# A change to a kernel

A Trainium2 kernel in raw Bass. Each change is traced through the code before it is run; then its result is given, and at the end why.

## The inputs

From the reference program:

~~~python
D_MODEL = 1024
BATCH = 1
SEQ = 256
DEPTH = 2
N_MIXERS = 2
N_POOL_LAYERS = (DEPTH + 1) // 2
N_MOBA_LAYERS = DEPTH // 2
POOL_WINDOWS = (2, 4, 8, 16)
N_POOL_GROUPS = len(POOL_WINDOWS)
POOL_GROUP = D_MODEL // N_POOL_GROUPS
HEAD_DIM = 64
N_HEADS = D_MODEL // HEAD_DIM
MOBA_BLOCK = 256
MOBA_TOPK = 3
Q_CHUNK = 128
NUM_BUCKETS = 32
MAX_DISTANCE = 1024
D_FF = 4 * D_MODEL
EPS = 1e-6
DEPTH_2 = 1
D_CONV = 1024
CONV_K = 31
D_RNN = 1280
LRU_HEADS = 16
LRU_BLOCK = D_RNN // LRU_HEADS
LRU_CONV_K = 4
LRU_C = 8.0
D_FF_2 = ((int(math.ceil(8 * D_MODEL / 3)) + 255) // 256) * 256
IN_SPLITS = (2 * D_CONV, D_RNN, D_RNN, D_MODEL, D_MODEL)
D_IN = sum(IN_SPLITS)
_drawn_inputs = setup_inputs
def setup_inputs(seed=0):
    out = dict(first_inputs(seed))
    for name, value in second_inputs(seed + 1).items():
        if name != "x":
            out[name + "_2"] = value
    return out
def setup_inputs(seed=0):
    import zlib
    import numpy as np
    out = dict(_drawn_inputs(seed))
    spreads = {}
    factors = {'norm_mix': 7.384,
     'norm_mlp': 3.835,
     'pool_scale': 3.608,
     'norm1_g_2': 4.959,
     'b_in_2': 3.388,
     'conv_dw_b_2': 12.495,
     'conv_ln_g_2': 142.965,
     'conv_ln_b_2': 132.477,
     'conv_b_out_2': 92.867,
     'lru_conv_b_2': 12.586,
     'lru_ba_2': 55.546,
     'lru_bx_2': 46.045,
     'norm2_g_2': 17.816,
     'norm_f_g_2': 23.239}
    for name, (base, spread) in spreads.items():
        noise = np.random.default_rng([zlib.crc32(name.encode()), seed]).standard_normal(out[name].shape)
        drawn = base * np.exp(spread * noise) if base else spread * noise
        out[name] = __import__('jax').numpy.asarray(drawn.astype(out[name].dtype))
    for name, factor in factors.items():
        out[name] = (out[name] * factor).astype(out[name].dtype)
    return out
~~~

## The kernel

This version passes the check below. Parts that the changes do not touch are left out, as marked.

~~~python
from contextlib import ExitStack, contextmanager
import math
import numpy as np
import concourse.bass as bass
from concourse import mybir
ALU = mybir.AluOpType
ACT = mybir.ActivationFunctionType
AX = mybir.AxisListType
F32 = mybir.dt.float32
F32R = mybir.dt.float32r
P = 128
SEQ = 256
D = 1024
DC = D // P
FFC = 4 * D // P
RC = 1280 // P
# ... lines 17 to 20 left out
TAPS, RTAPS = 31, 4
UT = 8
PAIR = 2 * UT * P
RAW = 4
HL = 4
LINE, HALF = 128, 16
ROW = 288
HI_LEAD = 4
LO_LEAD = 3
PHASES = [("pool", 2, 8), ("up0", 32, 32), ("down0", 32, 8), ("qkv", 24, 24), ("o", 8, 8),
          ("up1", 32, 32), ("down1", 32, 8), ("glu", 16, 16), ("rx", 10, 10), ("rg", 10, 10),
          ("gates", 8, 20), ("gb", 8, 8), ("ga", 8, 8), ("lru", 10, 8), ("conv", 8, 8),
          ("mix", 8, 8), ("ffn", 44, 44), ("w2", 22, 8)]
GLU_SPLIT = 8
WHOLE = ("rg", "gb", "ga", "lru")
# ... lines 36 to 45 stand in the diff
        units, tiles = units + u, tiles + t
        if name in ACT_READS:
            by_scalar += t
        else:
            by_vector += GLU_SPLIT if name == "glu" else t
    return units
N_UNITS = _phases()
N_PAIRS = N_UNITS // 2
def splits(u):
    return u + 1 - sum(n <= u for n in NATIVE)
def count_of(name, i, j):
    if isinstance(i, int):
        return splits(U0[name] + 8 * i + j)
    return 8 * i + splits(U0[name] + j)
SC1, SH1, G1, SC2, SH2, G2 = range(6)
# ... lines 61 to 65 left out
LRU_TILES, LAST_TILES = second_half(RC), second_half(F2C)
# ... lines 67 to 71 left out
def _columns():
    at = 0
    for name, k in (("c", DC), ("b_mod", 96), ("norm_mix", 16), ("norm_mlp", 16), ("pool_scale", 8),
                    ("norm_final", 8), ("norm1", 8), ("norm2", 8), ("norm_f", 8), ("b_in", 52),
                    ("dw_w", TAPS * DC), ("dw_b", DC), ("ln_g", DC), ("ln_b", DC), ("cb", DC),
                    ("rw", RTAPS * RC), ("rb", RC), ("ba", RC), ("bx", RC), ("lam", RC)):
# ... lines 78 to 81 left out
def gate_tiles():
    return [sorted({r // P for h in range(m * P // 80, (m * P + P - 1) // 80 + 1)
                    for r in range(80 * h, 80 * h + 80)}) for m in range(RC)]
# ... lines 85 to 96 left out
TAPS_AT = {"glu": [0, 0, 0, 0, 1, 1, 1, 1] + 5 * [7] + 3 * [4],
# ... lines 98 to 105 left out
ROWS = 4
# ... lines 107 to 110 left out
ROW_COUNT = [ROWS if g is None else len(kinds) for kinds, g in BATCHES]
MOD_AT = {("up0", 12): HEAD, ("up0", 20): HEAD + 1, ("up0", 28): HEAD + 2}
COLS_AT = {("up0", 14): HEAD, ("up0", 22): HEAD + 1, ("up0", 30): HEAD + 2}
def rows_before(b):
    return sum(ROW_COUNT[:b])
def rows_of(b):
    kinds, g = BATCHES[b]
    return [(kinds, p) for p in range(ROWS)] if g is None else [(8 * kind, g) for kind in kinds]
DOTS = [(base, p) for p in range(4) for base in (8 * G2, 48 + 8 * SC1, 48 + 8 * SH1)] + [(48 + 8 * G2, p) for p in range(4)]
DOTS_AT = {("down0", 8 * p + at): 3 * p + n for p in range(4) for n, at in enumerate((1, 2, 5))}
DOTS_AT.update({("down1", 8 * p): 12 + p for p in range(4)})
# ... lines 122 to 127 left out
def build(nc, weights, w_mod, w_dots, c_row, x_in, vectors, rel_bias, buckets, inv_count, identity, out):
    scratch = nc.dram_tensor("bias_by_distance", [HEADS, 384], F32, kind="Internal").ap()
    with ExitStack() as ctx:
        def sb(name, shape, dt=F32, where=ctx):
            return where.enter_context(nc.sbuf_tensor(name, shape, dt))
        def sem(name):
            return ctx.enter_context(nc.semaphore(name))
        def half_line(name, where=ctx):
            where.enter_context(nc.sbuf_tensor(f"{name}_half_line", [P, HALF], F32, align_bytes=LINE))
        raw = sb("raw", [P, RAW, PAIR])
        w_hi = ctx.enter_context(nc.sbuf_tensor("w_hi", [P, HL, UT * P], F32R, align_bytes=LINE))
        w_lo = sb("w_lo", [P, HL, UT * P], F32R)
        x = sb("x", [P, DC, SEQ])
        half_line("xg_lo")
        xg_lo = sb("xg_lo", [P, DC, ROW], F32R)
        with ExitStack() as part:
            half_line("xg_hi", part)
            xg_hi = sb("xg_hi", [P, DC, ROW], F32R, part)
# ... lines 146 to 159 left out
        acc = sb("acc", [P, SEQ])
        acc2 = sb("acc2", [P, SEQ])
        sq = sb("sq", [P, 2, SEQ])
        ab = sb("ab", [P, 2, SEQ + 2])
        sp = sb("sp", [P, 8, RC])
# ... lines 165 to 206 left out
        with ExitStack() as part:
            RXW = SEQ + RTAPS - 1
            UW = SEQ + TAPS - 1
            rx = sb("rx", [P, RC, RXW], F32, part)
            with ExitStack() as inner:
                half_line("act", inner)
                act_hi = sb("act_hi", [P, RC, SEQ], F32R, inner)
                act_lo = sb("act_lo", [P, RC, SEQ], F32R, inner)
            a2 = sb("a2", [P, RC, SEQ], F32, part)
            sb("behind_a2", [P, RC * SEQ + 2 * HALF], F32, part)
            u = sb("u", [P, DC, UW], F32, part)
            y = sb("y", [P, DC, SEQ], F32, part)
            grg = sb("grg", [P, RC, SEQ], F32, part)
            rt = sb("rt", [P, RC, SEQ], F32, part)
            ig = sb("ig", [P, RC, SEQ], F32, part)
            av = sb("av", [P, RC, SEQ], F32, part)
# ... lines 223 to 230 left out
        four = [ctx.enter_context(nc.psum_tensor(f"bank{b}", [P, 512], F32)) for b in range(4)]
        s_banks = ctx.enter_context(nc.psum_tensor("s_banks", [P, 2, 512], F32))
        banks = four + [s_banks[:, e, :] for e in range(2)] + [ctx.enter_context(nc.psum_tensor(f"bank{b}", [P, 512], F32)) for b in (6, 7)]
        row_banks, col_bank, pool_bank, stat_bank = (banks[4], banks[6]), banks[5], banks[7], banks[6]
        v_bank, t_banks, o_bank = banks[6], (banks[7], banks[6]), banks[3]
# ... lines 236 to 238 left out
        pe_units = sem("pe_units")
        tile_read = sem("tile_read")
# ... lines 241 to 266 left out
        acc_done = sem("acc_done")
        acc2_done = sem("acc2_done")
        xg_hi_done = sem("xg_hi_done")
        xg_lo_done = sem("xg_lo_done")
# ... lines 271 to 293 left out
        act_lo_done = sem("act_lo_done")
# ... lines 295 to 305 left out
        ln_sq, ln_silu, ln_hi, ln_lo = sem("ln_sq"), sem("ln_silu"), sem("ln_hi"), sem("ln_lo")
# ... lines 307 to 311 left out
            return vec[:, VEC[name] + k:VEC[name] + k + n]
        def loop_units(eng, name, step, end=None):
            n = PHASES[[p[0] for p in PHASES].index(name)][1] if end is None else end
            full = n // 8
            if full > 1:
                with eng.Fori(0, full) as i:
                    for j in range(8):
                        step(i, j)
                tail = range(8 * full, n)
            else:
                tail = range(n)
            for v in tail:
                step(v // 8, v % 8)
        def out_bank(name, v):
# ... lines 326 to 332 stand in the diff
                return (banks[5], banks[7], banks[4])[v - 4]
            if name == "lru" and 4 <= v < 7:
                return (banks[4], banks[5], banks[7])[v - 4]
            return banks[(B0[name] + v) % 4]
        def freed(name, v):
            v -= 4
            if v < 0:
                at = [p[0] for p in PHASES].index(name) - 1
                name = PHASES[at][0]
                v += PHASES[at][2]
            if name == "glu" and v >= GLU_SPLIT:
                return u_done, v // 2 + 1
            if name in ACT_READS:
                return act_read, A0[name] + v + 1
            return tile_read, T0[name] + v + 1
        def one(i, k=1):
            return bass.ds(i, k) if not isinstance(i, int) else slice(i, i + k)
# ... lines 350 to 356 left out
        def _(sp):
# ... lines 358 to 369 left out
            def pair(p, s, base=0):
                if not isinstance(p, int):
                    sp.wait_ge(lo_done, 2 * (p - RAW) + 2 - base)
                elif p >= RAW and 2 * (p - RAW) in NATIVE:
                    sp.wait_ge(pe_units, 2 * (p - RAW) + 2)
                elif p >= RAW:
# ... lines 376 to 402 left out
            for p in range(3, U0["qkv"] // 2):
# ... lines 404 to 412 left out
            p0 = U0["qkv"] // 2
            for n in range(12):
                pair_and_pieces(p0 + n)
                if n == 3:
                    sp.wait_ge(pe_units, U0["qkv"])
# ... lines 418 to 423 left out
            loops = (U0["glu"] // 2 - p0) // RAW
            with sp.Fori(0, loops) as i:
# ... lines 426 to 431 left out
            with sp.Fori(0, (N_PAIRS - p0) // RAW) as i:
# ... lines 433 to 439 left out
        def _(pool):
# ... lines 441 to 448 left out
            pool.wait_ge(pe_units, U0["glu"])
# ... lines 450 to 452 left out
        def _(pe):
            def product(dst, slot, s, r_hi, r_lo, start, stop, w=(w_hi, w_lo)):
                by_high(dst, slot, s, r_hi, r_lo, start, w)
                return by_low(dst, slot, s, r_hi, stop, w)
            def by_high(dst, slot, s, r_hi, r_lo, start, w=(w_hi, w_lo)):
                hi = w[0][:, slot, s * P:(s + 1) * P]
                pe.matmul(dst, hi, r_hi, start=start, stop=False, skip_group_check=True)
                pe.matmul(dst, hi, r_lo, start=False, stop=False, skip_group_check=True)
            def by_low(dst, slot, s, r_hi, stop, w=(w_hi, w_lo)):
                lo = w[1][:, slot, s * P:(s + 1) * P]
                return pe.matmul(dst, lo, r_hi, start=False, stop=stop, skip_group_check=True)
            def high_ready(name, i, j):
                pe.wait_ge(hi_done, count_of(name, i, j))
            def low_ready(name, i, j):
                pe.wait_ge(lo_done, count_of(name, i, j))
            def unit_ready(name, i, j):
                high_ready(name, i, j)
                low_ready(name, i, j)
            def row(b, r):
                if r == 0 and b == 1:
                    pe.wait_ge(var_done, 1)
                elif r == 0 and b:
# ... lines 475 to 478 left out
                for k in range(DC):
                    c = k % 4
                    mm = pe.matmul(row_bank[32 * c:32 * c + 32, 0:SEQ], cz[:, k, 31 - r:63 - r],
                                   mod_raw[:, n % SLOTS, SEQ * k:SEQ * (k + 1)], start=r == 0 and k < 4,
                                   stop=r == ROW_COUNT[b] - 1 and k >= 4, tile_position=(0, 32 * c), skip_group_check=True)
                mm.then_inc(mod_rows, 1)
# ... lines 485 to 487 left out
            def cols(b):
# ... lines 489 to 491 left out
                for half in range(2):
                    mm = pe.matmul(col_bank[:, ROWS * half:ROWS * half + ROWS], mod_row[:, b % 2, half * P:(half + 1) * P],
                                   pick[:], start=True, stop=True)
                mm.then_inc(mod_cols, 1)
# ... lines 496 to 500 left out
            def stats(ready, src, at=0, dst=stat_bank):
                pe.wait_ge(*ready)
                pe.matmul(dst[:, at:at + SEQ], ones[:], src[:], start=True, stop=True).then_inc(stat_mm, 1)
            pe.wait_ge(consts, 8)
            pe.wait_ge(c_act, 1)
            def pool_group(g):
                unit_ready("pool", 0, g // 2)
                pe.wait_ge(pool_in, g + 1)
                if g:
                    pe.wait_ge(tile_read, 2 * g)
                for m in (2 * g, 2 * g + 1):
                    for kk in range(2):
                        mm = product(pool_bank[:, SEQ * (m % 2):SEQ * (m % 2 + 1)], g // 2, 2 * (m % 4) + kk, pool_hi[:, 2 * g + kk, :],
                                     pool_lo[:, 2 * g + kk, :], kk == 0, kk == 1, (pool_w_hi, pool_w_lo))
                mm.then_inc(pool_mm, 1)
            def early(g, units=range(4)):
                pe.wait_ge(shift_done, g + 1)
                for j in units:
                    unit_ready("up0", 0, j)
                    for k in (2 * g, 2 * g + 1):
                        pe.wait_ge(xg_lo_done, k + 1)
                        mm = product(out_bank("up0", j)[:, 0:SEQ + 2], (U0["up0"] + j) % HL, k, xg_hi[:, k, 0:SEQ + 2],
                                     xg_lo[:, k, 0:SEQ + 2], k == 0, k == DC - 1)
                    if j == 0 and g in (0, 2):
                        mm.then_inc(pe_units, 1)
                    if g == 3:
                        mm.then_inc(pe_units, 1)
                        if j == 1:
                            stats((acc_done, 8), acc)
            row(0, 0)
            stats((stat_in, 1), acc)
# ... lines 532 to 534 left out
            pe.matmul(banks[0][0:HEADS, 0:384], rbx[:], bkt[:], start=True, stop=True).then_inc(bias_mm, 1)
# ... lines 536 to 554 left out
            pe.wait_ge(bias_cp, 1)
            early(0, (0, 1))
            row(5, 1)
            cols(5)
            pool_group(3)
            row(6, 0)
            early(1, (0, 1))
            row(6, 1)
            cols(6)
            early(0, (2, 3))
            row(7, 0)
            early(1, (2, 3))
            row(7, 1)
            early(2, (0,))
# ... lines 569 to 576 stand in the diff
                    pe.wait_ge(*((mod_read, HEAD), (tile_read, T0["up0"]), (mod_copied, HEAD))[j - 4])
                elif name in ("rx", "conv", "mix") or name == "glu" and 8 * i + j >= 4:
# ... lines 579 to 588 stand in the diff
                    mm = by_low(dst[:, 0:n], (U0[name] + j) % HL, k, r_hi[:, k, 0:n], k == DC - 1)
                mm.then_inc(pe_units, 1)
            def down(name, i, j):
                high_ready(name, i, j)
# ... lines 593 to 599 stand in the diff
                        pe.wait_ge(hid_lo_done, base + k + 1)
                    by_high(dst[:, 0:SEQ], (U0[name] + j) % HL, s, hid_hi[:, k, :], hid_lo[:, k, :], k == 0)
                low_ready(name, i, j)
                for s in range(UT):
                    k = 8 * (j % 4) + s
                    mm = by_low(dst[:, 0:SEQ], (U0[name] + j) % HL, s, hid_hi[:, k, :], k == FFC - 1)
                mm.then_inc(pe_units, 1)
# ... lines 607 to 631 stand in the diff
                            step(i, j)
            up_phase("up0")
            first_down("down0")
            def scores(a):
                pe.wait_ge(qkv_done, 3 * a + 2)
                if a:
                    pe.wait_ge(logit_done, a)
                else:
                    pe.wait_ge(mod_read, len(BATCHES))
                heads = [slice(64 * e, 64 * e + 64) for e in range(2)]
                for e, r in enumerate(heads):
                    pe.matmul(s_banks[:, e, 0:128], qT[r, a % 2, 0:128], kT[r, a % 2, 0:128], start=True, stop=True)
                for e, r in enumerate(heads):
                    mm = pe.matmul(s_banks[:, e, 128:384], qT[r, a % 2, 128:256], kT[r, a % 2, :], start=True, stop=True)
                mm.then_inc(score_done, 1)
# ... lines 647 to 654 left out
            def turn(a):
# ... lines 656 to 658 left out
                for e in range(2):
                    if e == 1:
                        pe.wait_ge(vt_copied, a + 1)
                    for b in range(3):
                        mm = pe.transpose(t_banks[e][:, b * P:(b + 1) * P], probn[:, e, b * P:(b + 1) * P], ident[:])
                    mm.then_inc(pt_done, 1)
            def weigh(a):
                pe.wait_ge(pt_copied, 2 * a + 2)
                if a:
                    pe.wait_ge(o_lo_done, a)
                for e in range(2):
                    dst = o_bank[64 * e:64 * e + 64, :]
                    pe.matmul(dst[:, 0:256], vtok[:, a % 2, 64 * e:64 * e + 64], pT[:, e, 0:256], start=True, stop=False,
                              skip_group_check=True)
                    mm = pe.matmul(dst[:, 128:256], vtok[:, a % 2, 128 + 64 * e:192 + 64 * e], pT[:, e, 256:384],
                                   start=False, stop=True, skip_group_check=True)
                mm.then_inc(pv_done, 1)
            def o_part(j, chunks):
                unit_ready("o", 0, j)
                pe.wait_ge(tile_read, T0["o"] + max(0, j - 3))
                for k in chunks:
                    pe.wait_ge(o_lo_done, k + 1)
# ... lines 681 to 692 stand in the diff
                if a >= 0:
                    scores(a)
                if a >= 1:
                    weigh(a - 1)
                qkv_unit(3 * j + 1)
                if a >= 0:
                    values(a)
                qkv_unit(3 * j + 2)
                if a >= 0:
                    turn(a)
            scores(DC - 1)
            weigh(DC - 2)
            o_part(0, range(0, 6))
            values(DC - 1)
            o_part(1, range(0, 6))
            o_part(2, range(0, 6))
            turn(DC - 1)
            for j in range(3):
                o_part(j, (6,))
            weigh(DC - 1)
            for j in range(8):
                o_part(j, (7,) if j < 3 else range(DC))
            up_phase("up1")
            first_down("down1")
            def native(name, v, src):
                at = U0[name] + v
                slot = (at // 2) % RAW
                pe.wait_ge(landed[slot], 16 * (at // 8 + 1))
                pe.wait_ge(*freed(name, v))
                for k in range(DC):
# ... lines 723 to 739 stand in the diff
                native("rg", v, h32)
            g = 0
            for n, (m, which, k, start, stop) in enumerate(GATES):
                w, s = GATE_AT[n]
                if s == 0:
                    unit_ready("gates", 0, w)
                if start:
                    pe.wait_ge(act_lo_done, max(gate_tiles()[m]) + 1)
                    pe.wait_ge(*freed("gates", g))
                mm = product(out_bank("gates", g)[:, 0:SEQ], (U0["gates"] + w) % HL, s, act_hi[:, k, :], act_lo[:, k, :],
                             start, stop)
                g += stop
                if n == len(GATES) - 1 or GATE_AT[n + 1][1] == 0:
                    mm.then_inc(pe_units, 1)
# ... lines 754 to 757 left out
            def lru(v):
                at, q = U0["lru"] + v, v % 5
                slot = (at // 2) % RAW
                pe.wait_ge(landed[slot], 16 * (at // 8 + 1))
                if v < 5:
                    pe.wait_ge(hb_done, q + 1)
                for s in range(UT):
                    m, k = (s % 4, 2 * q + s // 4) if v < 5 else LRU_TILES[UT * q + s]
                    if k == 0 and (m < 4 or m == 7):
                        pe.wait_ge(*freed("lru", m))
                    mm = pe.matmul(out_bank("lru", m)[:, 0:SEQ], raw[:, slot, ((at % 2) * UT + s) * P:((at % 2) * UT + s + 1) * P],
                                   rt[:, k, :], start=k == 0, stop=k == RC - 1, skip_group_check=True)
                mm.then_inc(pe_units, 1)
            def halves(name, v, per, r_hi, r_lo, ready):
                h, r = v // per, v % per
                high_ready(name, v // 8, v % 8)
                for s in range(UT):
                    k, m = 2 * r + s // 4, 4 * h + s % 4
# ... lines 776 to 782 stand in the diff
                    k, m = 2 * r + s // 4, 4 * h + s % 4
                    mm = by_low(out_bank(name, m)[:, 0:SEQ], (U0[name] + v) % HL, s, r_hi[:, k, :], k == 2 * per - 1)
                mm.then_inc(pe_units, 1)
            for v in range(10):
                lru(v)
                if v == 0:
# ... lines 789 to 802 stand in the diff
            for j in range(4):
                whole("ffn", 5, j, xg_hi, xg_lo, SEQ)
            for v in range(11):
                halves("w2", v, 11, f_hi, f_lo, (f_lo_done, 0))
            for v in range(11, 22):
                high_ready("w2", 0, v)
                for s in range(UT):
                    m, k = LAST_TILES[UT * (v - 11) + s]
                    by_high(banks[m][:, 0:SEQ], (U0["w2"] + v) % HL, s, f_hi[:, k, :], f_lo[:, k, :], k == 0)
                low_ready("w2", 0, v)
                for s in range(UT):
                    m, k = LAST_TILES[UT * (v - 11) + s]
                    mm = by_low(banks[m][:, 0:SEQ], (U0["w2"] + v) % HL, s, f_hi[:, k, :], k == F2C - 1)
                mm.then_inc(pe_units, 1)
            stats((acc_done, 53), acc, dst=banks[0])
        @block.scalar
        def _(act):
            def split(name, i, j):
                at = U0[name] + j + HI_LEAD
                if isinstance(i, int) and (8 * i + at >= N_UNITS or 8 * i + at in NATIVE):
                    return
                slot = (at // 2) % RAW
                act.wait_ge(landed[slot], 16 * i + 16 * (at // 8 + 1))
                if not isinstance(i, int) or 8 * i + at >= U0["up0"] + HL:
                    act.wait_ge(pe_units, 8 * i + at - HL + 1)
                act.activation(pool_w_hi[:, at, :] if name == "pool" and at < 2 else w_hi[:, at % HL, :], raw[:, slot, (at % 2) * UT * P:(at % 2 + 1) * UT * P],
# ... lines 829 to 835 left out
            def mod_work(name, v):
                if (name, v) in MOD_AT:
                    mod_copy(MOD_AT[name, v])
                if (name, v) == ("up0", 16):
# ... lines 840 to 850 left out
            act.activation(sp[:, 0, :], col("lam", 0, RC), ACT.Abs).then_inc(c_act, 1)
# ... lines 852 to 860 left out
            def high_square(g, b):
                act.wait_ge(gain_done, b + 1)
                for m in (2 * g, 2 * g + 1):
                    act.wait_ge(tile_read, m + 1)
                    act.activation(xg_hi[:, m, 0:SEQ], x[:, m, :], ACT.Copy, scale=gain[:, 1, m:m + 1]).then_inc(xg_hi_done, 1)
                for m in (2 * g, 2 * g + 1):
                    if m >= 2:
                        act.wait_ge(acc_done, m - 1)
# ... lines 869 to 892 left out
            def res_square(name, n, i, j, gains, m_end=None):
                m = 2 * i + j
                act.wait_ge(tile_read, 2 * i + (T0[name] + j + 1))
                if name == "down0":
                    act.wait_ge(gain_done, HEAD + 1 + m // 2)
                if gains is not None:
                    act.activation(chunk(xg_hi, m), chunk(x, m), ACT.Copy, scale=gains(m)).then_inc(xg_hi_done, 1)
                if name == "down1":
# ... lines 901 to 904 left out
            def col_at(name, m):
                return vec[:, bass.ds(m + VEC[name], 1)] if not isinstance(m, int) else col(name, m)
            def gain_at(n):
                return lambda m: gain[:, n, one(m)]
            def up(name, i, j):
                act.wait_ge(tile_read, 8 * i + (T0[name] + j + 1))
                base = 0 if name == "up0" else 32
# ... lines 912 to 914 left out
                if isinstance(i, int):
                    mod_work(name, 8 * i + j)
                if name == "up1" or 8 * i + j >= 7:
                    split(name, i, j)
                elif 8 * i + j in (0, 2, 4):
                    split(name, 0, 4 + j // 2)
            def up_phase(name, n):
                unrolled = 32 if name == "up0" else 16
                for v in range(unrolled):
                    if v == 0:
                        root(n)
                        if name == "up0":
# ... lines 927 to 929 left out
                if name == "up1":
                    act.preload_act_table(ACT.Relu)
                    with act.Fori(2, 4) as i:
                        for j in range(8):
                            up(name, i, j)
            def down(name, i, j, n, gains):
                if j % 4 == 3:
                    res_square(name, n, i, j // 4, gains)
                if name == "down0":
                    mod_work(name, 8 * i + j)
                split(name, i, j)
            up_phase("up0", 2)
            for v in range(32):
                down("down0", v // 8, v % 8, 1, gain_at(2))
# ... lines 944 to 957 left out
            def projected(j, part):
                v = 3 * j + part
                act.wait_ge(tile_read, T0["qkv"] + v + 1)
# ... lines 961 to 968 left out
                split("qkv", v // 8, v % 8)
# ... lines 970 to 992 left out
            up_phase("up1", 4)
            loop_units(act, "down1", lambda i, j: down("down1", i, j, 3, lambda m: gain1[:, one(m)]))
            def activate(name, n, k, dst, func, b):
                act.wait_ge(tile_read, T0[name] + n + 1)
                act.activation(dst, ab[:, n % 2, 0:SEQ], func, bias=col("b_in", b)).then_inc(z_done, 1)
            def activate_psum(name, n, dst, func, b):
                act.wait_ge(pe_units, U0[name] + n + 1)
                act.activation(dst, out_bank(name, n)[:, 0:SEQ], func, bias=col("b_in", b)).then_inc(act_read, 1)
            def xb_high(m):
                act.wait_ge(xb_done, m + 1)
                act.activation(act_hi[:, m, :], rx[:, m, RTAPS - 1:], ACT.Copy).then_inc(act_hi_done, 1)
# ... lines 1004 to 1011 left out
            for v in range(16):
# ... lines 1013 to 1019 left out
                if v % 2 == 1:
                    if m >= 2:
                        act.wait_ge(u_done, m - 1)
                    if v < GLU_SPLIT:
                        act.wait_ge(tile_read, T0["glu"] + v + 1)
                        src = ab[:, 1, 0:SEQ]
                    else:
                        act.wait_ge(pe_units, U0["glu"] + v + 1)
                        src = out_bank("glu", v)[:, 0:SEQ]
                    act.activation(sq[:, m % 2, :], src, ACT.Sigmoid, bias=col("b_in", v)).then_inc(z_done, 1)
                elif m >= 1:
                    first_tap(m - 1)
                split("glu", v // 8, v % 8)
            for v in range(10):
# ... lines 1034 to 1036 left out
                for m in range(RC):
# ... lines 1038 to 1042 left out
            act.wait_ge(pe_units, U0["rg"])
            act.activation(h32b[:, :, 0:SEQ], h32[:], ACT.Copy).then_inc(h32_moved, 1)
            for v in range(10, 20):
                for m in range(RC):
# ... lines 1047 to 1053 left out
            for v in range(GATE_UNITS):
                while g < 20 and GATE_DONE[g] == v:
                    m, which = g // 2, g % 2
                    act.wait_ge(pe_units, U0["gates"] + v + 1)
                    act.activation((rt, ig)[which][:, m, :], out_bank("gates", g)[:, 0:SEQ], ACT.Sigmoid,
# ... lines 1059 to 1061 left out
            act.wait_ge(act_read, A0["gates"] + 20)
            for m in range(RC):
                act.activation(av[:, m, :], rt[:, m, :], ACT.Exp, scale=sp[:, 6, m:m + 1]).then_inc(decay_done, 1)
            act.wait_ge(decay_done, RC)
            act.wait_ge(pe_units, U0["gb"])
            act.activation(a2[:], av[:], ACT.Square)
            for m in range(RC):
# ... lines 1069 to 1077 left out
            def ln_activate(m):
                act.activation(y[:, m, :], y[:, m, :], ACT.Silu, bias=col("ln_b", m), scale=col("ln_g", m)).then_inc(ln_silu, 1)
                act.wait_ge(ln_silu, m + 1)
                act.activation(xg_hi[:, m, 0:SEQ], y[:, m, :], ACT.Copy).then_inc(ln_hi, 1)
# ... lines 1082 to 1094 left out
            for m in range(8):
                split("conv", 0, m)
                act.wait_ge(m_done, m + 1)
                act.activation(act_hi[:, m, :], sga[:, m, :], ACT.Copy).then_inc(act_hi_done, 1)
            for m in range(8):
                res_square("mix", 4, 0, m, lambda m: col("norm2", m))
                split("mix", 0, m)
            def ffn(i, j):
                if j % 2 == 0:
                    act.wait_ge(tile_read, 8 * i + (T0["ffn"] + j + 1))
                    act.activation(sq[:, (j // 2) % 2, :], ab[:, 0, 0:SEQ], ACT.Silu).then_inc(f_silu, 1)
                split("ffn", i, j)
            for j in range(8):
                if j == 0:
                    root(8)
                ffn(0, j)
            act.preload_act_table(ACT.Silu)
            with act.Fori(1, 5) as i:
                for j in range(8):
                    ffn(i, j)
            for j in range(4):
                ffn(5, j)
            for v in range(22):
                for m in W2_DONE.get(v, ()):
                    res_square("w2", 5, 0, m, None)
                split("w2", v // 8, v % 8)
            root(9)
        @block.vector
        def _(ve):
# ... lines 1124 to 1128 left out
            def split(name, i, j):
                at = U0[name] + j + LO_LEAD
                if isinstance(i, int) and (8 * i + at >= N_UNITS or 8 * i + at in NATIVE):
                    return
                slot = (at // 2) % RAW
                ve.wait_ge(hi_done, count_of(name, i, j + LO_LEAD))
                hi, lo = (pool_w_hi[:, at, :], pool_w_lo[:, at, :]) if name == "pool" and at < 2 else (w_hi[:, at % HL, :], w_lo[:, at % HL, :])
                ve.tensor_tensor(lo, raw[:, slot, (at % 2) * UT * P:(at % 2 + 1) * UT * P], hi.bitcast(F32), ALU.subtract).then_inc(lo_done, 1)
            def rsqrt(n, dst, first=True):
# ... lines 1138 to 1141 left out
                link(ve.tensor_tensor(dst, newt[:, 1, :], newt[:, 0, :], ALU.mult))
# ... lines 1143 to 1145 left out
            def norm(n, nv, dst, src=stat_bank):
                variance(n, nv, src)
                rsqrt(nv, dst)
# ... lines 1149 to 1204 left out
            ve.tensor_reduce(acc[:], over_chunks(h_pad[:, :, 16:]), AX.X, ALU.add).then_inc(stat_in, 1)
# ... lines 1206 to 1219 left out
            def pool_means(g):
# ... lines 1221 to 1223 left out
                sums = [s2[:, c, :], s4[:, 2 * g - 2:2 * g, :], s8[:, 2 * g - 4:2 * g - 2, :], s16[:, 0:2, :]][:g + 1]
# ... lines 1225 to 1235 left out
            def pool_residual(g):
                ve.wait_ge(pool_mm, g + 1)
                for m in (2 * g, 2 * g + 1):
                    ve.scalar_tensor_tensor(x[:, m, :], pool_bank[:, SEQ * (m % 2):SEQ * (m % 2 + 1)], gate0[:, m:m + 1], x[:, m, :],
                                            ALU.mult, ALU.add).then_inc(tile_read, 1)
            def operand(g, b):
# ... lines 1242 to 1247 left out
                for m in (2 * g, 2 * g + 1):
                    ve.wait_ge(xg_hi_done, m + 1)
                    ve.scalar_tensor_tensor(xg_lo[:, m, 0:SEQ], x[:, m, :], gain[:, 1, m:m + 1], xg_hi[:, m, 0:SEQ].bitcast(F32),
                                            ALU.mult, ALU.subtract).then_inc(xg_lo_done, 1)
                for m in (2 * g, 2 * g + 1):
                    ve.wait_ge(sq_done, m + 1)
                    if m:
                        ve.wait_ge(acc_done, m)
                        ve.tensor_tensor(acc[:], acc[:], sq[:, m % 2, :], ALU.add).then_inc(acc_done, 1)
                    else:
                        ve.tensor_copy(acc[:], sq[:, 0, :]).then_inc(acc_done, 1)
# ... lines 1259 to 1264 left out
            ve.tensor_copy(bydist[:], banks[0][0:HEADS, 0:384]).then_inc(bias_cp, 1)
# ... lines 1266 to 1290 left out
            def evict(name, i, j):
                ve.wait_ge(pe_units, 8 * i + (U0[name] + j + 1))
                src = out_bank(name, 8 * i + j if name == "up0" else j)
                ve.tensor_tensor(ab[:, j % 2, :], src[:, 0:SEQ + 2], rstd[:], ALU.mult).then_inc(tile_read, 1)
# ... lines 1295 to 1325 left out
            def up_phase(name, n):
# ... lines 1327 to 1332 left out
                unrolled = 32 if name == "up0" else 16
# ... lines 1334 to 1339 left out
            def clear(n, two=False):
                ve.memset(acc[:], 0.0).then_inc(acc_done, 1)
                if two:
                    ve.memset(acc2[:], 0.0).then_inc(acc2_done, 1)
            def residual(name, i, j, gate):
                m = 2 * i + j
                dst, src = chunk(x, m), out_bank(name, j)[:, 0:SEQ]
                if gate is None:
                    ve.tensor_tensor(dst, src, dst, ALU.add).then_inc(tile_read, 1)
                else:
                    g = modv[:, gate + m:gate + m + 1] if isinstance(m, int) else modv[:, bass.ds(m + gate, 1)]
                    ve.scalar_tensor_tensor(dst, src, g, dst, ALU.mult, ALU.add).then_inc(tile_read, 1)
            def finish(name, n, i, j, gains):
                m = 2 * i + j
                if gains is not None:
                    ve.wait_ge(xg_hi_done, 2 * i + (8 * n + j + 1))
                    src = xg_hi[:, one(m), 0:SEQ].rearrange("p a n -> p (a n)")
                    dst = xg_lo[:, one(m), 0:SEQ].rearrange("p a n -> p (a n)")
                    ve.scalar_tensor_tensor(dst, chunk(x, m), gains(m), src.bitcast(F32), ALU.mult, ALU.subtract)\
                        .then_inc(xg_lo_done, 1)
                ve.wait_ge(sq_done, 2 * i + (8 * n + j + 1))
                ve.wait_ge(acc_done, 2 * i + (9 * n + j))
                if name == "down1":
                    ve.wait_ge(acc2_done, 2 * i + (j + 1))
                    ve.tensor_tensor(acc2[:], acc2[:], sq[:, 1, :], ALU.add).then_inc(acc2_done, 1)
                ve.tensor_tensor(acc[:], acc[:], sq[:, 0 if name == "down1" else j % 2, :], ALU.add).then_inc(acc_done, 1)
            def down(name, n, i, j, gate, gains):
                mod_work(name, 8 * i + j)
                if name == "down1" and 8 * i + j == 2:
                    softplus()
                if j % 4 < 3:
                    split(name, i, j)
                else:
                    ve.wait_ge(pe_units, 8 * i + (U0[name] + j + 1))
                    residual(name, i, j // 4, gate)
                    split(name, i, j)
                    finish(name, n, i, j // 4, gains)
# ... lines 1377 to 1406 left out
            def projected(j, part):
                v = 3 * j + part
                ve.wait_ge(pe_units, U0["qkv"] + v + 1)
                if v >= 2:
                    ve.wait_ge(qkv_done, v - 1)
                ve.tensor_tensor(ab[:, v % 2, :], out_bank("qkv", v)[:, 0:SEQ + 2], rstd[:], ALU.mult).then_inc(tile_read, 1)
# ... lines 1413 to 1435 left out
            for j in range(8):
                ve.wait_ge(pe_units, U0["o"] + j + 1)
# ... lines 1438 to 1446 left out
            def scaled(name, v, w=SEQ):
                ve.wait_ge(pe_units, U0[name] + v + 1)
                ve.tensor_tensor(ab[:, v % 2, 0:SEQ], out_bank(name, v)[:, 0:SEQ], rstd[:, 0:SEQ], ALU.mult).then_inc(tile_read, 1)
# ... lines 1450 to 1456 left out
            def low(n, m, src, ready):
                ve.wait_ge(*ready)
                ve.wait_ge(act_hi_done, n + 1)
                ve.tensor_tensor(act_lo[:, m, :], src, act_hi[:, m, :].bitcast(F32), ALU.subtract).then_inc(act_lo_done, 1)
# ... lines 1461 to 1476 left out
            for v in range(16):
# ... lines 1478 to 1485 left out
                if v == 8:
                    ve.tensor_copy(var[:], acc2[:]).then_inc(var_done, 1)
# ... lines 1488 to 1505 left out
                more_taps(TAPS_AT["glu"][v])
# ... lines 1507 to 1527 left out
            for v in range(16):
                if v == 0:
                    ve.wait_ge(act_read, A0["gates"] + 20)
                    link(ve.tensor_tensor(ig[:], ig[:], rx[:, :, RTAPS - 1:], ALU.mult))
                if v == MULT_AT:
                    ve.wait_ge(decay_done, 2 * RC)
# ... lines 1534 to 1541 left out
            def layernorm_steps(v):
                if v == 0:
                    ve.wait_ge(tap_done, LAST_TAPS)
                    ve.tensor_reduce(acc2[:], over_chunks(y[:]), AX.X, ALU.add).then_inc(stat_in, 1)
# ... lines 1546 to 1553 left out
                if v == 2:
                    ve.wait_ge(ln_sq, 1)
                    ve.tensor_reduce(acc2[:], over_chunks(u[:, :, 0:SEQ]), AX.X, ALU.add).then_inc(stat_in, 1)
# ... lines 1557 to 1560 left out
            for v in range(10):
# ... lines 1562 to 1565 left out
                for m in {5: (0, 1, 2, 3), 7: (4,), 8: (5,), 9: (6, 7)}.get(v, ()):
                    ve.wait_ge(pe_units, U0["lru"] + (5 if m < 4 else LRU_UNIT[m] + 1))
                    if m == 0:
                        ve.wait_ge(act_read, A0["ga"] + 8)
                    ve.tensor_tensor(sgb[:, m, :], out_bank("lru", m)[:, 0:SEQ], sgb[:, m, :], ALU.mult).then_inc(tile_read, 1)
                layernorm_steps(v)
                if 5 < v:
                    for m in (2 * v - 12, 2 * v - 11):
                        ve.wait_ge(ln_hi, m + 1)
                        ve.tensor_tensor(xg_lo[:, m, 0:SEQ], y[:, m, :], xg_hi[:, m, 0:SEQ].bitcast(F32), ALU.subtract).then_inc(ln_lo, 1)
            for m in range(8):
                ve.wait_ge(pe_units, U0["conv"] + m + 1)
                ve.scalar_tensor_tensor(sga[:, m, :], out_bank("conv", m)[:, 0:SEQ], col("cb", m), sga[:, m, :], ALU.add,
                                        ALU.mult).then_inc(tile_read, 1)
# ... lines 1580 to 1582 left out
                ve.wait_ge(tile_read, T0["conv"] + m + 1)
# ... lines 1584 to 1586 left out
            for m in range(8):
                ve.wait_ge(pe_units, U0["mix"] + m + 1)
# ... lines 1589 to 1593 left out
            def ffn(i, j):
                t = 8 * i + (T0["ffn"] + j + 1)
                ve.wait_ge(pe_units, 8 * i + (U0["ffn"] + j + 1))
                ve.tensor_tensor(ab[:, j % 2, 0:SEQ], out_bank("ffn", j)[:, 0:SEQ], rstd[:, 0:SEQ], ALU.mult).then_inc(tile_read, 1)
                split("ffn", i, j)
                if j % 2 == 1:
                    m, b = 4 * i + j // 2, (j // 2) % 2
                    ve.wait_ge(tile_read, t)
# ... lines 1602 to 1616 left out
            for v in range(22):
                split("w2", v // 8, v % 8)
                for m in W2_DONE.get(v, ()):
                    ve.wait_ge(pe_units, U0["w2"] + (11 if m < 4 else LAST_UNIT[m] + 1))
# ... lines 1621 to 1644 left out
def stream(inputs):
    units = []
# ... lines 1647 to 1742 left out
~~~

## The check

Each version is built for the chip and then run in the instruction-level simulator with its race detector on. The run must end, and the outputs must be finite and agree with the reference within bounds. A version can fail by a data race, a semaphore race, a deadlock, NaN or inf, wrong values, a read of memory that it has not written, or a refusal by the build. The simulator fills memory that was never written with NaN and refuses most reads of bytes that still belong to an earlier tile.

## Change 1, to the kernel above

~~~diff
--- before.py
+++ after.py
@@ -36,10 +36,11 @@
 ACT_READS = ("rg", "gates", "gb", "ga")
 U0, B0, T0, A0, NATIVE = {}, {}, {}, {}, set()
 def _phases():
-    units = tiles = by_vector = by_scalar = 0
+    units = tiles = by_vector = by_scalar = turned = 0
     for name, u, t in PHASES:
-        U0[name], B0[name], T0[name], A0[name] = units, tiles, by_vector, by_scalar
+        U0[name], B0[name], T0[name], A0[name] = units, tiles + turned, by_vector, by_scalar
         if name == "glu":
+            B0[name], turned = tiles + 2, 2
             NATIVE.update(range(units + GLU_SPLIT, units + u))
         if name in WHOLE:
             NATIVE.update(range(units, units + u))
@@ -326,7 +327,7 @@
             if name in ("down0", "down1"):
                 return banks[v % 2]
             if name == "qkv":
-                return banks[v % 3]
+                return banks[(v + 2) % 3]
             if name == "w2":
                 return banks[v]
             if name == "up0" and v in (4, 5, 6):
@@ -569,8 +570,7 @@
             cols(7)
             early(2, (1, 2, 3))
             early(3)
-            def whole(name, i, j, r_hi, r_lo, n, ready=None):
-                high_ready(name, i, j)
+            def bank_free(name, i, j):
                 if name == "qkv":
                     pe.wait_ge(tile_read, T0[name] + 8 * i + j - 2)
                 elif name == "up0" and i == 0 and j in (4, 5, 6):
@@ -579,10 +579,29 @@
                     pe.wait_ge(*freed(name, 8 * i + j))
                 else:
                     pe.wait_ge(tile_read, 8 * i + (T0[name] + j - 3))
+            def first_two(name, r_hi, r_lo, n, ready):
+                early_chunks = DC - 2
+                for part in (range(0, early_chunks), range(early_chunks, DC)):
+                    for j in range(2):
+                        dst, slot = out_bank(name, j), (U0[name] + j) % HL
+                        if part[0] == 0:
+                            high_ready(name, 0, j)
+                            bank_free(name, 0, j)
+                        for k in part:
+                            if j == 0:
+                                pe.wait_ge(ready[0], ready[1] + k + 1)
+                            by_high(dst[:, 0:n], slot, k, r_hi[:, k, 0:n], r_lo[:, k, 0:n], k == 0)
+                        if part[0] == 0:
+                            low_ready(name, 0, j)
+                        for k in part:
+                            mm = by_low(dst[:, 0:n], slot, k, r_hi[:, k, 0:n], k == DC - 1)
+                        if part[-1] == DC - 1:
+                            mm.then_inc(pe_units, 1)
+            def whole(name, i, j, r_hi, r_lo, n):
+                high_ready(name, i, j)
+                bank_free(name, i, j)
                 dst = out_bank(name, 8 * i + j if name in ("up0", "qkv") else j)
                 for k in range(DC):
-                    if j == 0 and ready is not None:
-                        pe.wait_ge(ready[0], ready[1] + k + 1)
                     by_high(dst[:, 0:n], (U0[name] + j) % HL, k, r_hi[:, k, 0:n], r_lo[:, k, 0:n], k == 0)
                 low_ready(name, i, j)
                 for k in range(DC):
@@ -593,7 +612,7 @@
                 base = 0 if name == "down0" else 32
                 dst = out_bank(name, j // 4)
                 if j % 4 == 0:
-                    pe.wait_ge(tile_read, 2 * i + (T0[name] + j // 4 - 1))
+                    pe.wait_ge(tile_read, 2 * i + (T0[name] + j // 4 - (1 if not isinstance(i, int) or i or j else 3)))
                 for s in range(UT):
                     k = 8 * (j % 4) + s
                     if j < 4:
@@ -607,25 +626,27 @@
                 if name == "down0":
                     mod_work(name, 8 * i + j)
             def first_down(name):
-                pe.wait_ge(tile_read, T0[name])
-                if name == "down0":
-                    for v in range(32):
-                        down(name, v // 8, v % 8)
-                else:
-                    loop_units(pe, name, lambda i, j: down(name, i, j))
+                for v in range(32 if name == "down0" else 8):
+                    down(name, v // 8, v % 8)
+                if name == "down1":
+                    with pe.Fori(1, 4) as i:
+                        for j in range(8):
+                            down(name, i, j)
             def up_phase(name):
-                pe.wait_ge(tile_read, T0[name])
+                if name == "up0":
+                    pe.wait_ge(tile_read, T0[name])
                 sums = (acc_done, 8 if name == "up0" else 26)
                 pe.wait_ge(shift_done, 4 if name == "up0" else 6)
                 def step(i, j):
-                    whole(name, i, j, xg_hi, xg_lo, SEQ + 2, (xg_lo_done, 0 if name == "up0" else 16))
+                    whole(name, i, j, xg_hi, xg_lo, SEQ + 2)
                     if isinstance(i, int):
                         mod_work(name, 8 * i + j)
                 unrolled = 32 if name == "up0" else 16
-                for v in range(4 if name == "up0" else 0, unrolled):
+                if name == "up1":
+                    first_two(name, xg_hi, xg_lo, SEQ + 2, (xg_lo_done, 16))
+                    stats(sums, acc)
+                for v in range(4 if name == "up0" else 2, unrolled):
                     step(v // 8, v % 8)
-                    if v == 0:
-                        stats(sums, acc)
                 if name == "up1":
                     with pe.Fori(2, 4) as i:
                         for j in range(8):
@@ -681,12 +702,13 @@
                     mm = product(out_bank("o", j)[:, 0:SEQ], (U0["o"] + j) % HL, k, o_hi[:, k, :], o_lo[:, k, :], k == 0, k == DC - 1)
                     if k == DC - 1:
                         mm.then_inc(pe_units, 1)
-            pe.wait_ge(tile_read, T0["qkv"])
             pe.wait_ge(shift_done, 5)
             def qkv_unit(v):
-                whole("qkv", v // 8, v % 8, xg_hi, xg_lo, SEQ + 2, (xg_lo_done, 8))
                 if v == 0:
+                    first_two("qkv", xg_hi, xg_lo, SEQ + 2, (xg_lo_done, 8))
                     stats((acc_done, 17), acc)
+                elif v > 1:
+                    whole("qkv", v // 8, v % 8, xg_hi, xg_lo, SEQ + 2)
             for j in range(DC):
                 a = j - 1
                 qkv_unit(3 * j)
@@ -723,17 +745,16 @@
                     mm = pe.matmul(out_bank(name, v)[:, 0:SEQ], raw[:, slot, ((at % 2) * UT + k) * P:((at % 2) * UT + k + 1) * P],
                                    src[:, k, 0:SEQ], start=k == 0, stop=k == DC - 1)
                 mm.then_inc(pe_units, 1)
-            pe.wait_ge(tile_read, T0["glu"])
-            for v in range(16):
+            first_two("glu", xg_hi, xg_lo, SEQ, (xg_lo_done, 24))
+            stats((acc_done, 35), acc)
+            stats((acc2_done, 9), acc2, SEQ)
+            for v in range(2, 16):
                 if v < GLU_SPLIT:
-                    whole("glu", v // 8, v % 8, xg_hi, xg_lo, SEQ, (xg_lo_done, 24) if v == 0 else None)
+                    whole("glu", v // 8, v % 8, xg_hi, xg_lo, SEQ)
                 else:
                     if v == GLU_SPLIT:
                         pe.wait_ge(h32_done, DC)
                     native("glu", v, h32)
-                if v == 0:
-                    stats((acc_done, 35), acc)
-                    stats((acc2_done, 9), acc2, SEQ)
             for v in range(10):
                 whole("rx", v // 8, v % 8, xg_hi, xg_lo, SEQ)
             for v in range(10):
@@ -776,7 +797,7 @@
                     if h == 0 and s % 4 == 0:
                         pe.wait_ge(ready[0], ready[1] + k + 1)
                     if r == 0 and s < 4:
-                        pe.wait_ge(*((tile_read, T0[name]) if name == "w2" else freed(name, m)))
+                        pe.wait_ge(*((tile_read, T0[name] + m - 3) if name == "w2" else freed(name, m)))
                     by_high(out_bank(name, m)[:, 0:SEQ], (U0[name] + v) % HL, s, r_hi[:, k, :], r_lo[:, k, :], k == 0)
                 low_ready(name, v // 8, v % 8)
                 for s in range(UT):
@@ -789,14 +810,16 @@
                     stats((stat_in, 2), acc2)
                 if v == 3:
                     stats((stat_in, 3), acc2)
-            for j in range(8):
-                whole("conv", 0, j, xg_hi, xg_lo, SEQ, (ln_lo, 0))
-            for j in range(8):
-                whole("mix", 0, j, act_hi, act_lo, SEQ, (act_lo_done, RC))
-            for j in range(8):
-                whole("ffn", 0, j, xg_hi, xg_lo, SEQ, (xg_lo_done, 32))
-                if j == 0:
-                    stats((acc_done, 44), acc)
+            first_two("conv", xg_hi, xg_lo, SEQ, (ln_lo, 0))
+            for j in range(2, 8):
+                whole("conv", 0, j, xg_hi, xg_lo, SEQ)
+            first_two("mix", act_hi, act_lo, SEQ, (act_lo_done, RC))
+            for j in range(2, 8):
+                whole("mix", 0, j, act_hi, act_lo, SEQ)
+            first_two("ffn", xg_hi, xg_lo, SEQ, (xg_lo_done, 32))
+            stats((acc_done, 44), acc)
+            for j in range(2, 8):
+                whole("ffn", 0, j, xg_hi, xg_lo, SEQ)
             with pe.Fori(1, 5) as i:
                 for j in range(8):
                     whole("ffn", i, j, xg_hi, xg_lo, SEQ)
~~~

### Trace

1. The hunks in order:
- `_phases`: `B0` gains `turned`. For glu it is `tiles + 2`, and every later phase is shifted by 2. This touches PSUM banks only.
- `out_bank("qkv")`: `v % 3` becomes `(v + 2) % 3`.
- `whole` is split into `bank_free` and `whole`. The new `first_two` runs units 0 and 1 over chunks 0..5, then over 6..7. It touches `w_hi`/`w_lo` slots, two banks and `pe_units`.
- `down`: the first bank wait is T0-3 for i=0, j=0, and T0+2i+j//4-1 elsewhere.
- `first_down`: the leading `tile_read` wait goes; down1 peels 8 units, then runs `Fori(1, 4)`.
- `up_phase`: the leading wait stays only for up0; up1 uses `first_two`, then `stats`.
- qkv and glu: the leading `tile_read` waits go; `first_two` comes first and the stats follow it.
- `halves`: the w2 wait goes from `T0[name]` to `T0[name] + m - 3`.
- conv, mix, ffn: `first_two`, then j=2..7.

2. Constants from `PHASES`. Tiles before each phase: up0 8, down0 40, qkv 48, o 72, up1 80, down1 112, glu 120, rx 136, rg 146, gates 156, gb 176, ga 184, lru 192, conv 200, mix 208, ffn 216, w2 260. U0: up0 2, down0 34, qkv 66, o 90, up1 98, down1 130, glu 162, rx 178, lru 222, conv 232, mix 240, ffn 248, w2 292. T0 (tiles that the vector engine reads): up0 8, down0 40, qkv 48, o 72, up1 80, down1 112, glu 120, rx 128, lru 138, conv 146, mix 154, ffn 162, w2 206. New B0 mod 4: o 0, up1 0, glu 2, rx 2, rg 0, gates 2, gb 2, ga 2, lru 2, conv 2, mix 2, ffn 2.

3. down0 into qkv. down0 ends with tile 6 in bank 0 (`tile_read` 47) and tile 7 in bank 1 (48). qkv 0 goes to bank 2 after 46; that bank's last reader was up0 tile 30 at 39. qkv 1 goes to bank 0 after 47, and qkv 2 to bank 1 after 48. qkv 3 goes to bank 2 after 49, which is qkv 0 read. `projected` reads `out_bank("qkv", v)`, the same map. The wait `T0[name] + 8 * i + j - 2` closes this.

4. Can `first_two` deadlock on unit 1's weights? For qkv the hi of unit 67 is split at down0 v=29 and needs `pe_units` 64. The lo of 67 is split at v=30, before the `finish` of chunk 7 at v=31. Neither needs a qkv unit done. For up1, lo 99 comes at o j=6; for conv, lo 233 comes at lru v=8 by the lead of 3; for mix, lo 241 comes at conv m=6. All of these need only units of the preceding phase. Slots are U0 and U0+1 mod 4, and `act.wait_ge(pe_units, 8 * i + at - HL + 1)` protects them until the unit increments. No cycle.

5. Two accumulation groups are open at once in `first_two`. They lie in different banks, and each starts once with `k == 0`. The Trainium skill's PSUM page limits a `first_mm` clear to the one bank written, so neither group loses its bits. j=1 does not repeat the chunk waits, but j=0 on the same queue has met them for the same part. Units 0 and 1 increment `pe_units` in order. Closed.

6. Stats now come after unit 1. Vector's norm may block on `stat_mm`, but by then the lo of U0..U0+2 is split (qkv: 66, 67, 68), so `first_two` can finish. `acc_done` 17, 26, 35 and 44 are unchanged. Closed.

7. o into up1: waits 77 and 78 are o tiles 4 and 5, in banks 0 and 1. Correct. up1 into down1: bank 0 was last held by up1 tile 28, read at 80+29=109, and the new wait is 112-3=109. j=4 waits 112, covering tile 29 in bank 1. i=1, j=0 waits 113, tile 0 of down1. For down0 the first wait is 37=8+29. The `hid_lo_done` waits guard the operand. Closed. `Fori(1, 4)` continues at i=1 with the same expressions.

8. down1 into glu: glu 0..3 lie in banks 2, 3, 0, 1 with waits 117..120. Down1 tile 6 (bank 0) is read at 119 and tile 7 (bank 1) at 120, so glu 2 and 3 are exact. Banks 2 and 3 were freed at 111 and 112. Closed.

9. glu to ffn through `freed`: rx 0 is in bank 2, as is glu 12. lru 0 is in bank 2, as is ga 4. lru 7 is in bank 1, as is lru 3. conv 0 is in bank 2; its wait on lru 4 also covers lru 0, evicted earlier. conv 3 is in bank 1 with lru 7. mix 0 matches conv 4. ffn 0 waits 159, which is mix tile 4 in bank (210+4)%4=2. The constant shift cancels in all of these.

10. ffn into w2: does the constant shift cancel here too? `if name == "w2": return banks[v]` is absolute and does not use `B0`. Ffn tiles 40, 41, 42, 43 lie in (218+t)%4 = 2, 3, 0, 1. Vector's increments for them bring `tile_read` to 203, 204, 205, 206.
The new w2 waits are 206+m-3: m=0 waits 203, m=1 204, m=2 205, m=3 206.
- m=0 writes bank 0, holding tile 42, which is read only at 205. Two short.
- m=1 writes bank 1, holding tile 43, read at 206. Two short.
- m=2 writes bank 2 (tile 40, 203) and m=3 writes bank 3 (tile 41, 204). Both safe.

11. Does another wait order bank 0? `high_ready("w2", 0, 0)` needs hi of unit 292, split by ACT in `ffn(5, 0)` (248+40+4) behind `tile_read` 203 only. The `f_lo_done` wait at s=0 has k=0, so it asks for 1, met long before. `low_ready` for w2 stands after all eight `by_high` calls. The last ffn unit, 291, needs its lo, which Vector splits at ffn 40, after reading tile 40 only. So nothing orders PE's `by_high(out_bank("w2", 0)...)` with `start` behind Vector's `tensor_tensor(ab[:, j % 2, 0:SEQ], out_bank("ffn", j)...)` for tile 42. Bank 1 is the same: tile 43 is read only after `pe_units` 292, just as PE moves on to w2.
The PSUM page says that a TensorE write and a VectorE read of one bank and quadrant at once is a collision, besides the overwrite of columns 0..255 before they are read.

12. Weighing: the rotation elsewhere is consistent, and no deadlock, unwritten read or illegal operand was found. The fault is the w2 wait, which assumes that the last ffn tiles lie in banks 0..3 in order while `turned` puts them in 2, 3, 0, 1. The missing order is there on every schedule. The overwrite could also give wrong values, but the race should be met first. Forecast: a data race on PSUM banks 0 and 1 between the w2 matmuls and the last ffn evictions.

Verdict before the run: it fails with a data race (chance of passing: 4 in 100).

### Result

The version failed with a data race.

~~~text
PsumBankConflict: PSUM bank conflict (core 0): PE WRITE(bank0) and the earlier DVE READ(bank0) both use PSUM bank 0, partitions 0-31, and nothing orders them: the earlier instruction is DVE instruction #1385 and engine PE is only synchronized with DVE instructions through #1379.
Prior Instruction I-12466 : DVE TensorTensor wait:S[pe_units]>=291 out=[dt.float32@ab_set:[[516, 128], [1, 256]]] in=[dt.float32@bank0_set:[[512, 128], [1, 256]], dt.float32@rstd_set:[[258, 128], [1, 256]]] op=AluOpType.mult  update:S[tile_read]++1
Current Instruction I-7397 :  PE Matmult wait:S[tile_read]>=203 out=[dt.float32@bank0_set:[[512, 128], [1, 256]]] in=[dt.float32r@f_hi_set:[[5632, 128], [1, 256]], dt.float32r@w_hi_set:[[4096, 128], [1, 128]]] start_tensor_calc=True stop_tensor_calc=False tile_size=(128, 128) tile_position=(0, 0) 
~~~

## Trying a fix

Steps 10 and 11 found this. The message's Matmult waits for `tile_read` 203 and writes `bank0`; the unordered DVE read #1385 waits for `pe_units` 291, so it is ffn tile 42. Each w2 bank needs its own tile's count: 205, 206, 203, 204.

~~~diff
--- before.py
+++ after.py
@@ -798,5 +798,5 @@
                         pe.wait_ge(ready[0], ready[1] + k + 1)
                     if r == 0 and s < 4:
-                        pe.wait_ge(*((tile_read, T0[name] + m - 3) if name == "w2" else freed(name, m)))
+                        pe.wait_ge(*((tile_read, T0[name] + (m + 2) % 4 - 3) if name == "w2" else freed(name, m)))
                     by_high(out_bank(name, m)[:, 0:SEQ], (U0[name] + v) % HL, s, r_hi[:, k, :], r_lo[:, k, :], k == 0)
                 low_ready(name, v // 8, v % 8)
~~~

With `(m + 2) % 4 - 3`, banks 0 to 3 wait for 205, 206, 203 and 204, the counts of tiles 42, 43, 40 and 41. The version before the change waited for 206 at once, so no wait asks more than one that already passed. The other phases keep their banks matched in steps 3 and 7 to 9. What remains is a fault later in w2 or in an omitted line; the chance of that is small. Chance of passing: 93 in 100.

The patched version passed the check.

The run confirms that this wait was the only fault that the check meets; the patched version was not run on a chip. The patch cures it, for bank 1 as well, though no run tested that bank alone. It gives up part of the staggering: m=0 comes first in PE's queue and waits for 205, so the counts 203 and 204 never let m=2 or m=3 start earlier. Issuing those two first would let them; that was not tried.

## Why change 1 failed

The deciding rule is that an engine may rewrite a bank and quadrant that another engine reads only when something orders it behind the last reader, here that reader's count; it comes from the code and the message. The old full wait `T0[name]`, 206, protected any bank choice. The Trainium skill's PSUM page makes a TensorE write overlapping a VectorE read of one bank and quadrant a hardware error in which the colliding read mostly returns wrong data, so the fault can also give wrong results on a chip.

The trace in hindsight. Step 10 decided it, and step 11 showed that no other wait orders the pair; both hold. The second half of step 10, bank 1, is the same fault, and the patched version lacks it. Its pass also supports, in the simulator, the closures of steps 3 to 9 on `first_two`, the shortened waits and the shifted rotation. Step 4's timing for the o, lru and conv splits rests partly on left-out lines, and the cause does not need it.

To carry over. When a bank rotation is shifted and a full wait is cut to one count per tile, recompute for each phase boundary which tile last held each bank, especially in a phase that names banks absolutely instead of through the shifted base.
